# A change to a kernel

A Trainium2 kernel in Tile. Each change is traced through the code before it is run; then its result is given, and at the end why.

## The inputs

From the reference program:

~~~python
D_MODEL = 1024
BATCH = 1
SEQ = 256
DEPTH = 1
DEC_BATCH = 1
DEC_SEQ = 2048
PAST_LEN = 128
D_MIX = D_MODEL
HEAD_DIM = 64
N_Q_HEADS = (D_MIX // 2) // HEAD_DIM
N_KV_HEADS = 2
Q_PER_KV = N_Q_HEADS // N_KV_HEADS
D_ATTN = N_Q_HEADS * HEAD_DIM
D_KV = N_KV_HEADS * HEAD_DIM
D_LRU = D_MIX - D_ATTN
N_LRU_BLOCKS = 8
LRU_BLOCK = D_LRU // N_LRU_BLOCKS
LRU_C = 8.0
CONV_W = 4
CONV_PAD = (2, 1)
D_IN = D_ATTN + 2 * D_KV + 2 * D_LRU
D_FF = 4 * D_MODEL
GRID_W = 64
ROPE_HALF = HEAD_DIM // 2
ROPE_THETA = 10000.0
Q_BLOCK = 128
EPS = 1e-6
kernel_name = "hymba_rglru_axial_gqa_encoder"
_drawn_inputs = setup_inputs
def setup_inputs(seed: int = 0) -> dict:
    key = jax.random.key(seed)
    ks = jax.random.split(key, 20)
    f32 = jnp.float32
    def nrm(k, shape, scale):
        return jax.random.normal(k, shape, f32) * scale
    a0 = jax.random.uniform(ks[12], (DEPTH, 2, D_LRU), f32, minval=0.9, maxval=0.999)
    return {
        "x_prompt": nrm(ks[0], (BATCH, SEQ, D_MODEL), 1.0),
        "x_sample": nrm(ks[1], (DEC_BATCH, DEC_SEQ, D_MODEL), 1.0),
        "norm_mix_g": 1.0 + nrm(ks[2], (DEPTH, D_MODEL), 0.02),
        "w_in": nrm(ks[3], (DEPTH, D_MODEL, D_IN), D_MODEL ** -0.5),
        "q_norm_g": 1.0 + nrm(ks[4], (DEPTH, HEAD_DIM), 0.02),
        "k_norm_g": 1.0 + nrm(ks[5], (DEPTH, HEAD_DIM), 0.02),
        "conv_w": nrm(ks[6], (DEPTH, CONV_W, D_LRU), CONV_W ** -0.5),
        "conv_b": nrm(ks[7], (DEPTH, D_LRU), 0.01),
        "lru_wa": nrm(ks[8], (DEPTH, 2, N_LRU_BLOCKS, LRU_BLOCK, LRU_BLOCK), LRU_BLOCK ** -0.5),
        "lru_ba": nrm(ks[9], (DEPTH, 2, D_LRU), 0.01),
        "lru_wx": nrm(ks[10], (DEPTH, 2, N_LRU_BLOCKS, LRU_BLOCK, LRU_BLOCK), LRU_BLOCK ** -0.5),
        "lru_bx": nrm(ks[11], (DEPTH, 2, D_LRU), 0.01),
        "lru_lambda": jnp.log(a0) - jnp.log1p(-a0),
        "w_out": nrm(ks[13], (DEPTH, D_MIX, D_MODEL), D_MIX ** -0.5),
        "norm_mlp_g": 1.0 + nrm(ks[14], (DEPTH, D_MODEL), 0.02),
        "w_up": nrm(ks[15], (DEPTH, D_MODEL, D_FF), D_MODEL ** -0.5),
        "w_down": nrm(ks[16], (DEPTH, D_FF, D_MODEL), D_FF ** -0.5),
        "norm_final_g": 1.0 + nrm(ks[17], (D_MODEL,), 0.02),
    }
def setup_inputs(seed=0):
    import zlib
    import numpy as np
    out = dict(_drawn_inputs(seed))
    spreads = {}
    factors = {'norm_mix_g': 4.647,
     'q_norm_g': 8.0,
     'k_norm_g': 8.0,
     'lru_ba': 36.691,
     'lru_bx': 33.948,
     'norm_mlp_g': 10.885,
     'norm_final_g': 8.213,
     'conv_b': 6.241}
    for name, (base, spread) in spreads.items():
        noise = np.random.default_rng([zlib.crc32(name.encode()), seed]).standard_normal(out[name].shape)
        drawn = base * np.exp(spread * noise) if base else spread * noise
        out[name] = __import__('jax').numpy.asarray(drawn.astype(out[name].dtype))
    for name, factor in factors.items():
        out[name] = (out[name] * factor).astype(out[name].dtype)
    return out
~~~

## The kernel

This version passes the check below. Parts that the changes do not touch are left out, as marked.

~~~python
import itertools
import math
from contextlib import ExitStack
import numpy as np
import concourse.bass as bass
import concourse.tile as tile
from concourse import mybir
from concourse._compat import with_exitstack
from concourse.masks import make_identity
F32 = mybir.dt.float32
FR = mybir.dt.float32r
AF = mybir.ActivationFunctionType
ALU = mybir.AluOpType
AX = mybir.AxisListType
PSUM = bass.MemoryType.PSUM
P = 128
D = 1024
KC = D // P
SEQ = 256
DEC = 2048
T = SEQ + DEC
NT = 512
EPS = 1e-6
# ... lines 24 to 39 stand in the diff
V_QG, V_QGS, V_KG, V_KGS = 24, 25, 26, 27
V_CW, V_CB = 28, 44
V_BA, V_BX, V_LAM = 48, 56, 64
NV = 72
def f32(ap):
    return ap.bitcast(F32)
class Ticks:
    def __init__(self):
        self.active = []
    def spawn(self, g):
        self.active.append(g)
        return g
    def tick(self):
        for g in list(self.active):
            if next(g, self) is self:
                self.active.remove(g)
# ... lines 56 to 59 left out
def trunk(ctx, tc, xT, w_in, w_out, w_up, w_down, vecs, wa, wx, cos, sin, outT):
    nc = tc.nc
    mm = nc.tensor.matmul
    act = nc.scalar.activation
    tt = nc.vector.tensor_tensor
    stt = nc.vector.scalar_tensor_tensor
    ts = nc.vector.tensor_scalar
    gtt = nc.gpsimd.tensor_tensor
    scan = nc.vector.tensor_tensor_scan
    load = nc.sync.dma_start
    store = nc.sync.dma_start
    def loadr(out, src):
        load(f32(out), src)
    ticks = Ticks()
    tick, spawn = ticks.tick, ticks.spawn
    const = ctx.enter_context(tc.tile_pool(name="const", bufs=1))
    dram = ctx.enter_context(tc.tile_pool(name="dram", bufs=1, space=bass.MemoryType.DRAM))
    def dtile(shape, name):
        return dram.tile(shape, F32, name=name, tag=name)
    def ctile(shape, name, dt=F32):
        return const.tile(shape, dt, name=name, tag=name)
    vec = ctile([P, NV], "vec")
    load(vec, vecs)
    def vcol(i):
        return vec[:, i:i + 1]
    eps = ctile([P, 1], "eps")
# ... lines 86 to 88 left out
    ones_d = ctile([P, P], "ones_d")
    nc.vector.memset(ones_d, 1.0 / D)
    segs = [("p", 0, SEQ)] + [(f"s{i}", SEQ + NT * i, NT) for i in range(4)]
    k_d = {r: dtile([2, P, n], f"k_d{r}") for r, n in (("p", SEQ), ("s", DEC))}
    v_d = {r: dtile([P, n // P, 2, P], f"v_d{r}") for r, n in (("p", SEQ), ("s", DEC))}
    q_d = {r: dtile([4, 2, P, n], f"q_d{r}") for r, _, n in segs}
    a_d = {r: dtile([4, 2, P, n], f"a_d{r}") for r, _, n in segs}
    r_d = {r: dtile([4, 2, P, n], f"r_d{r}") for r, n in (("p", SEQ), ("s", DEC))}
    gel_d = {r: dtile([4, P, n], f"gel_d{r}") for r, n in (("p", SEQ), ("s", DEC))}
    sp_d = [[dtile([P, DEC], f"sp{i}_d{c}") for i in range(3)] for c in range(4)]
    x2_d = {r: dtile([8, P, n], f"x2_d{r}") for r, _, n in segs}
    class WStream:
# ... lines 101 to 109 left out
        def load(self, end):
            while self.at[0] < end:
                i = self.at[0]
                hi, _, first = self.saved[i]
                if first or hi is None:
                    self.f[i] = self._tile("wf", F32, i)
                    load(self.f[i], self.srcs[i])
                self.at[0] += 1
        def advance(self, now):
            self.load(min(now + self.ahead[0], len(self.srcs)))
            for st, a in list(enumerate(self.ahead))[1:]:
                while self.at[st] < min(now + a, len(self.srcs)):
                    i = self.at[st]
                    if i in self.kept:
                        tile_ = self.kept[i][st - 1]
                    else:
                        tile_ = self._tile(("wh", "wl")[st - 1], FR, i)
                    hi, lo, first = self.saved[i]
                    if st == 1:
                        self.h[i] = tile_
                        if i in self.f:
                            self.copy(i)(tile_, self.f[i])
                            if first and hi is not None:
                                store(hi, f32(tile_))
                        else:
                            loadr(tile_, hi)
                    else:
                        self.l[i] = tile_
                        f = self.f.pop(i, None)
                        if first:
                            self.sub(i)(tile_, f, f32(self.h[i]), op=ALU.subtract)
                            store(lo, f32(tile_))
                        else:
                            loadr(tile_, lo)
                    self.at[st] += 1
        def __getitem__(self, ik):
            i, k = ik
            s = slice(P * k, P * k + P)
            return self.h[i][:, s], self.l[i][:, s]
    def faster(g, every):
# ... lines 150 to 158 stand in the diff
        mm(ps, wh, xh, start=first, stop=False)
        mm(ps, wh, xl, start=False, stop=False)
        mm(ps, wl, xh, start=False, stop=last)
    def rsqrt_newton(ps, r, w, mul):
        act(r, ps, AF.Abs_reciprocal_sqrt, bias=eps)
# ... lines 164 to 172 stand in the diff
            keys += [("o", m + e, b) for b in range(2) for e in range(2)]
        keys += [(step, e) for step in up_down() for e in range(2)]
    srcs, saved, scratch = [], [], {}
    for key in keys:
        if key[0] == "i":
            w, e = w_in[key[1]], key[2]
        elif key[0] == "o":
# ... lines 180 to 183 left out
        srcs.append(halves(w)[e])
        first = key not in scratch
        if first:
            scratch[key] = [dtile([P, 512], f"w{t}_d{len(scratch)}") if t == "l" or key[0] == "i" else None
                            for t in ("h", "l")]
# ... lines 189 to 195 stand in the diff
    def mm_tile(name):
        return ps_m.tile([P, NT], F32, tag=next(banks[0]), name=name)
    half = []
    for i in range(2):
        o = ctile([P, P], f"ones_{i}", FR)
        nc.vector.memset(f32(o), 0.0)
        nc.vector.memset(f32(o[:, 64 * i:64 * i + 64]), 1.0)
        half.append(o)
# ... lines 204 to 206 left out
    def load_keys(r, k1, k2, o, n):
        for k, i in ((k1[0:64], 0), (k1[64:128], 1), (k2[0:64], 0)):
            loadr(k[:, :, o:o + n], k_d[r][i, :, o:o + n].rearrange("(a p) n -> p a n", a=2))
    def load_cat(r, t0, n, up):
        cat = []
        for i in range(4):
            c4 = up.tile([P, G, n], FR, tag=f"u{i % 2}", name=f"cat{i}")
            src = a_d[r][:, i] if i < 2 else r_d["p" if r == "p" else "s"][:, i - 2, :, t0:t0 + n]
            loadr(c4, src.rearrange("c p n -> p c n"))
            cat.append(c4)
        return cat
    with ExitStack() as c1:
        hp = c1.enter_context(tc.tile_pool(name="h1", bufs=2))
        cp = c1.enter_context(tc.tile_pool(name="c1", bufs=1))
        xs_ = right.enter_context(ExitStack())
        xp = xs_.enter_context(tc.tile_pool(name="x1", bufs=KC, side="right"))
        sb = c1.enter_context(tc.tile_pool(name="s1", bufs=1))
        sl = c1.enter_context(tc.tile_pool(name="sl1", bufs=2))
        lr = c1.enter_context(tc.tile_pool(name="lru", bufs=1))
        ps_a = c1.enter_context(tc.tile_pool(name="psa1", bufs=1, space=PSUM))
        ps_g = c1.enter_context(tc.tile_pool(name="psg1", bufs=3, space=PSUM))
        ones_h = cp.tile([P, P], F32, name="ones_h")
# ... lines 229 to 297 stand in the diff
        lam = vec[:, V_LAM:V_LAM + 8]
        lt = [ctile([P, 8], f"lt{i}") for i in range(5)]
        hrate = ctile([P, 8], "hrate")
        qrate = ctile([P, 8], "qrate")
        ts(lt[0], lam, -1.0, None, op0=ALU.mult)
        tt(lt[1], lt[0], lam, op=ALU.max)
        act(lt[1], lt[1], AF.Exp, scale=-1.0 / 16)
        for _ in range(4):
            tt(lt[1], lt[1], lt[1], op=ALU.mult)
        ts(lt[2], lt[1], 2.0, None, op0=ALU.add)
        nc.vector.reciprocal(lt[2], lt[2])
        tt(lt[1], lt[1], lt[2], op=ALU.mult)
        tt(lt[2], lt[1], lt[1], op=ALU.mult)
        ts(lt[3], lt[2], 1.0 / 17, 1.0 / 15, op0=ALU.mult, op1=ALU.add)
        for c in (13, 11, 9, 7, 5, 3, 1):
            tt(lt[3], lt[3], lt[2], op=ALU.mult)
            ts(lt[3], lt[3], 1.0 / c, None, op0=ALU.add)
        tt(lt[3], lt[3], lt[1], op=ALU.mult)
        ts(lt[4], lt[0], 0.0, None, op0=ALU.max)
        stt(out=lt[4], in0=lt[3], scalar=2.0, in1=lt[4], op0=ALU.mult, op1=ALU.add)
        ts(hrate, lt[4], -4.0, None, op0=ALU.mult)
        ts(qrate, lt[4], 2.0, None, op0=ALU.mult)
        hba = ctile([P, 16], "hba")
        ts(hba, vec[:, V_BA:V_BA + 16], 0.5, None, op0=ALU.mult)
        qkg = ctile([P, 4], "qkg")
# ... lines 323 to 329 stand in the diff
                for b in range(2):
                    store(wgf[64 * b:64 * b + 64, g, :, 64 * b:64 * b + 64],
                          src[:, 2 * c + b].rearrange("d i o -> i d o"))
            wgh = cp.tile([P, 2, 2, P], FR, tag="wgh", name="wgh", bufs=2)
# ... lines 334 to 378 stand in the diff
                load(sn[:, :pw], sin[:, p0:p0 + pw])
                q3, s3 = (t.rearrange("p (a m) -> p a m", m=pw) for t in (qq, sw[:, :w]))
                c3, n3 = (t[:, :pw].unsqueeze(1).to_broadcast([P, w // pw, pw]) for t in (ct, sn))
                stt(out=q3, in0=q3, scalar=g[:, 0:1], in1=c3, op0=ALU.mult, op1=ALU.mult)
# ... lines 383 to 407 stand in the diff
                nc.tensor.transpose(pt[:, i * P:(i + 1) * P], v[:, i * P:(i + 1) * P], ident)
            yield
            p4 = pt.rearrange("p (i f) -> p i f", f=P)
            for o in range(0, n // P, 2):
                vt = sl.tile([P, NT], FR, tag="xh", name="vt", bufs=2)
                vv = vt.rearrange("p (i k f) -> p i k f", i=2, k=2)
                for kv in range(2):
                    src = p4[:, o:o + 2, 64 * kv:64 * kv + 64]
                    hi = vv[:, :, kv, 64 - 64 * kv:128 - 64 * kv]
                    act(hi, src, AF.Copy)
                    tt(vv[:, :, kv, 64 * kv:64 * kv + 64], src, f32(hi), op=ALU.subtract)
                store(v_d[r][:, t0 // P + o:t0 // P + o + 2], f32(vv))
                yield
        def lru_gates(gates, xb, xc, gt, o, m, c):
            act(xc[:, o:o + m], xb[:, 0:m], AF.Identity, scale=vcol(V_CW + 4 * c), bias=vcol(V_CB + c))
            for j in range(1, 4):
                stt(out=xc[:, o:o + m], in0=xb[:, j:j + m], scalar=vcol(V_CW + 4 * c + j),
                    in1=xc[:, o:o + m], op0=ALU.mult, op1=ALU.add)
            xh = sl.tile([P, NT], FR, tag="xh", name="xh", bufs=2)
            act(xh[:, :m], xc[:, o:o + m], AF.Copy)
            xl = sl.tile([P, NT], FR, tag="xl", name="xl", bufs=2)
            gtt(xl[:, :m], xc[:, o:o + m], f32(xh[:, :m]), op=ALU.subtract)
            yield
            for d in range(2):
                for g in range(2):
                    ps = ps_g.tile([P, NT], F32, tag="g", name="ps_g")
                    mm3(ps[:, :m], gates[0][:, g, d, :], gates[1][:, g, d, :], xh[:, :m], xl[:, :m], True, True)
                    gi = 8 * g + 4 * d + c
# ... lines 436 to 442 stand in the diff
            s2 = lr.tile([P, 2, LW], F32, tag="s2", name="s2")
            sf, sb_ = s2[:, 0, :], s2[:, 1, :]
            left = {}
            for (xb, o, m, c) in pieces:
                if c not in gate_w:
                    while any(g in ticks.active for g in left.get(c - 2, ())):
                        yield
                    gate_w[c] = load_gates(c)
                g = lru_gates(gate_w[c], xb, xc, [[af, ab], [vf, vb]], o, m, c)
                next(g)
                convs[gen] -= 1
                left.setdefault(c, []).append(spawn(g))
                yield
            while any(g in ticks.active for l in left.values() for g in l):
                yield
            for (a, s, v, d) in ((af, sf, vf, 0), (ab, sb_, vb, 1)):
                for (o, m, c, _) in groups:
                    q = slice(4 * d + c, 4 * d + c + 1)
                    act(s[:, o:o + m], a[:, o:o + m], AF.Tanh, scale=qrate[:, q], bias=qrate[:, q])
                    act(a[:, o:o + m], a[:, o:o + m], AF.Exp, scale=hrate[:, q], bias=hrate[:, q])
                stt(out=v[:, :w], in0=v[:, :w], scalar=1.0, in1=xc[:, :w], op0=ALU.add, op1=ALU.mult)
            yield
            act(s2[:, :, :w], s2[:, :, :w], AF.Sqrt, scale=0.25)
            for (a, s, v) in ((af, sf, vf), (ab, sb_, vb)):
                stt(out=s[:, :w], in0=a[:, :w], scalar=1.0, in1=s[:, :w], op0=ALU.add, op1=ALU.mult)
                gtt(s[:, :w], s[:, :w], v[:, :w], op=ALU.mult)
            yield
            for (o, m, c, carry) in groups:
                scan(sf[:, o:o + m], af[:, o:o + m], sf[:, o:o + m], 0.0 if carry is None else carry,
                     op0=ALU.mult, op1=ALU.add)
# ... lines 473 to 479 stand in the diff
            for c in range(4):
                ge = sb.tile([P, NT], F32, tag="b", name="ge", bufs=3)
                load(ge[:, :SEQ], gel_d["p"][c])
                lru_out(sl, r_d["p"][c], ge[:, :SEQ], *[t[:, SEQ * c:SEQ * c + SEQ] for t in done], 0.0)
                yield
        def lru_sample(c, xb, hf, gen):
            gate_w.pop(c, None)
            mine = cuts[2:] if hf else cuts[:2]
            t0 = mine[0][0]
            n = sum(m for _, m in mine)
            done = []
            yield from lru([(xb[:, o - t0:], o - t0, m, c) for o, m in mine],
                           [(0, n, c, cfw[:, c:c + 1] if hf else None)], n, done, gen)
            if hf == 0:
                nc.vector.tensor_copy(cfw[:, c:c + 1], done[2][:, n - 1:n])
            for d, t in zip(sp_d[c], done):
# ... lines 496 to 501 left out
            rh = pool.tile([P, NT], FR, tag="xh", name="rh", bufs=2)
# ... lines 503 to 507 left out
        def attention_p(heads):
            def xa(name, dt=FR):
                return xp.tile([P, NT], dt, tag="xa", name=name)
            k1, k2, vv = [xp.tile([P, NT], FR, tag="xb", name=t) for t in ("k1p", "k2p", "vvp")]
# ... lines 512 to 517 left out
            for j in heads:
                o_sb = xp.tile([P, NT], F32, tag="xb", name="osbp")
                accs = []
                for kv in range(2):
                    rows = slice(64 * kv, 64 * kv + 64)
                    other = slice(64 - 64 * kv, 128 - 64 * kv)
                    qd, ql = xa("qdp"), xa("qlp")[0:65]
# ... lines 525 to 529 left out
                        s = ps_m.tile([P, NT], F32, tag="m2", name="s_mxp")
# ... lines 531 to 535 left out
                    pm = ps_m.tile([P, NT], F32, tag="m2", name="pmp")
# ... lines 537 to 540 left out
                    pfs, parts = [], []
                    for c in range(2):
                        ks = slice(c * P, (c + 1) * P)
                        s = ps_m.tile([P, NT], F32, tag="m2", name="s_tp")
                        mm(s, k1[:, kv, ks], qd, start=True, stop=False)
                        mm(s, k2[0:65, kv, ks], ql, start=False, stop=True)
                        pf = xa("pfp", F32)
# ... lines 548 to 556 left out
                    po = ps_m.tile([P, NT], F32, tag="m2", name="pop")
# ... lines 558 to 560 left out
                    act(sh[rows, :], po[other, :], AF.Copy)
                    tt(o_sb[rows, :], po[rows, :], sh[rows, :], op=ALU.add)
                    ah, al = [xp.tile([P, NT], FR, tag="xb", name=t) for t in ("ahp", "alp")]
                    act(ah, pfs[1], AF.Copy)
                    tt(al, pfs[1], f32(ah), op=ALU.subtract)
                    accs += [(half[kv], ah), (half[kv], al)]
                    yield
                pden = ps_m.tile([P, NT], F32, tag="m2", name="pdenp")
                for i, (hv, t) in enumerate(accs):
                    mm(pden, hv, t, start=i == 0, stop=i == 3)
                rc = xa("rcp", F32)
                nc.vector.reciprocal(rc, pden)
                gtt(o_sb, o_sb, rc, op=ALU.mult)
                yield
                oh, ol = xa("ohp"), xa("olp")
                act(oh, o_sb, AF.Copy)
# ... lines 577 to 583 stand in the diff
        queue = []
        closed = []
        def lru_worker():
            while queue or not closed:
                if queue:
# ... lines 589 to 644 stand in the diff
                    xs_.close()
                    u_p2 = right.enter_context(tc.tile_pool(name="up2", bufs=2, side="right"))
                    h_p2 = right.enter_context(tc.tile_pool(name="hp2", bufs=1, side="right"))
                    cat = load_cat("p", 0, SEQ, u_p2)
                if 6 <= m < 10:
                    c = m - 6
                    gen = 1 + c + 4 * hf
                    while convs.get(gen - 2):
                        tick()
                    xb = lr.tile([P, XW], F32, tag="xb", name="xb", bufs=2)
                    if hf == 0:
                        nc.vector.memset(xb[:, 0:2], 0.0)
                        off = 2
                    else:
                        nc.vector.tensor_copy(xb[:, 0:4], tail[:, c, :])
                        nc.vector.memset(xb[:, 1028:1029], 0.0)
# ... lines 661 to 681 stand in the diff
                    convs[gen] = 3 if hf else 2
# ... lines 683 to 696 stand in the diff
        banks[0] = itertools.cycle(("m0", "m1"))
        sm = c2.enter_context(tc.tile_pool(name="m2", bufs=1))
        kvp = c2.enter_context(tc.tile_pool(name="kv", bufs=1))
        qp = c2.enter_context(tc.tile_pool(name="q2", bufs=2))
        pp = c2.enter_context(tc.tile_pool(name="p2", bufs=3))
        sb = c2.enter_context(tc.tile_pool(name="s2", bufs=2))
        ps_s = c2.enter_context(tc.tile_pool(name="pss", bufs=2, space=PSUM))
        ps_x = c2.enter_context(tc.tile_pool(name="psx", bufs=1, space=PSUM))
        kv_s = [kvp.tile([P, 2, DEC], FR, tag="k1", name="k1"), kvp.tile([65, 2, DEC], FR, tag="k2", name="k2"),
                kvp.tile([P, DEC // P, 320], FR, tag="vv", name="vv2")]
# ... lines 707 to 717 left out
        for r, _, _ in segs[1:]:
# ... lines 719 to 725 left out
        def load_q(u):
            _, _, _, q, _, nj = units[u]
# ... lines 728 to 731 left out
        def load_ql(u):
            _, _, _, q, _, nj = units[u]
            ql = qp.tile([65, NT], FR, tag="ql", name="ql2")
# ... lines 735 to 737 left out
        def guard(u):
# ... lines 739 to 742 left out
            ql = load_ql(u)
# ... lines 744 to 762 left out
        def finish(u, accs, o_sb, sd):
            _, _, _, _, out, nj = units[u]
# ... lines 765 to 775 left out
            oh = sb.tile([P, NT], FR, tag="dh", name="oh", bufs=2)
            act(oh, o_sb, AF.Copy)
            ol = sb.tile([P, NT], FR, tag="dl", name="ol", bufs=2)
# ... lines 779 to 785 left out
        def combine(u, po, pq, acc):
# ... lines 787 to 789 left out
            if kv == 0:
                pair[:] = [sb.tile([P, NT], F32, tag="osb", name="osb", bufs=1),
                           sb.tile([P, NT], F32, tag="sd", name="sd", bufs=1), []]
# ... lines 793 to 799 left out
            ah = sb.tile([P, NT], FR, tag="dh", name="dh", bufs=2)
            act(ah, acc, AF.Copy)
            al = sb.tile([P, NT], FR, tag="dl", name="dl", bufs=2)
# ... lines 803 to 808 left out
        def attention():
# ... lines 810 to 813 left out
            for u, (kvt, nk, kv, _, _, _) in enumerate(units):
                nkc = nk // P
                k1, k2, vv = kvt
                qd, ql = qt.pop(u)
                g = guard(u + 1) if u + 1 < len(units) else iter(())
                acc = sb.tile([P, NT], F32, tag="acc2", name="acc2", bufs=2)
                po = ps_x.tile([P, NT], F32, tag="o", name="po")
                pq = ps_m.tile([P, NT], F32, tag="m2", name="pq")
# ... lines 822 to 836 left out
        def values(u, po, pq, acc, vv, kv, nkc, qd, ql, k1, k2):
            p = {}
            whole, part = 192 * kv, 64 + 64 * kv
            for c in range(nkc + LAG):
                if c < nkc:
                    ks = slice(c * P, (c + 1) * P)
# ... lines 843 to 900 left out
        def final(r, t0, n, ys, r2):
            acc = sm.tile([P, NT], F32, tag="accf", name="accf", bufs=1)
# ... lines 903 to 913 left out
            rr = sm.tile([P, NT], F32, tag="accf", name="r3", bufs=1)
# ... lines 915 to 943 left out
        def last_end(t0, s, ys, sums):
# ... lines 945 to 949 left out
            rr = sm.tile([P, NT], F32, tag="xr", name="rl", bufs=2)[:, s]
# ... lines 951 to 958 left out
        def mlp(r, t0, n, hp, up, yp, cat, last=False):
            hh = hp.tile([P, KC, n], FR, tag="hh", name="h2h")
            hl = hp.tile([P, KC, n], FR, tag="hl", name="h2l")
            acc = sm.tile([P, NT], F32, tag="r2", name="accm", bufs=1)
# ... lines 963 to 1005 left out
            if last:
                uh, ul = us[NG - 1]
                for o in range(0, n, n // 2):
                    s = slice(o, o + n // 2)
                    sq = sm.tile([P, NT], F32, tag="accf", name="sql", bufs=1)
# ... lines 1011 to 1022 left out
        def lru_back(ob):
            for c in range(4):
                init = 0.0
                for t0, m in reversed(cuts):
                    s = slice(t0, t0 + m)
                    ts_ = [ob.tile([P, NT], F32, tag=t, name=t, bufs=2)[:, :m] for t in ("ab", "ub", "hf", "ge")]
                    for d, t in zip(sp_d[c] + [gel_d["s"][c]], ts_):
                        load(t, d[:, s])
                    ab, ub, hf, ge = ts_
# ... lines 1032 to 1045 left out
        hp = c2.enter_context(tc.tile_pool(name="h2", bufs=1))
        yp = c2.enter_context(tc.tile_pool(name="y2", bufs=8))
        up = c2.enter_context(tc.tile_pool(name="u2", bufs=2))
        for b, (r, t0, n) in list(enumerate(segs))[1:]:
# ... lines 1050 to 1052 left out
        ticks.drain()
# ... lines 1054 to 1066 left out
def _constants():
    pos = np.arange(DEC)
# ... lines 1069 to 1106 left out
def kernel(**inputs):
# ... lines 1108 to 1112 left out
    for name in _INS:
        arrays[f"in_{name}_dram"] = lay[name]
        args.append(nc.dram_tensor(f"in_{name}_dram", lay[name].shape, mybir.dt.from_np(lay[name].dtype),
                                   kind="ExternalInput").ap())
    args.append(nc.dram_tensor("out_0_dram", (D, T), F32, kind="ExternalOutput").ap())
# ... lines 1118 to 1122 left out
~~~

## The check

Each version is built for the chip and then run in the instruction-level simulator with its race detector on. The run must end, and the outputs must be finite and agree with the reference within bounds. A version can fail by a data race, a semaphore race, a deadlock, NaN or inf, wrong values, a read of memory that it has not written, or a refusal by the build. The simulator fills memory that was never written with NaN and refuses most reads of bytes that still belong to an earlier tile. Tile gives a tile its slot at its first write; tiles of one tag take their slots in the order in which the code first writes them, while other ready work may be reordered; a deadlock over slots is found when the kernel is built.

## Change 1, to the kernel above

~~~diff
--- before.py
+++ after.py
@@ -24,16 +24,16 @@
 NFF = 32
 G = 4
 NG = NFF // G
-NORM_AT = 9
+RAW_AT = 13
 EVERY = 5
 LRU_EVERY = 1
 EVAC = 300
-ORDER_S = [6, 0, 2, 7, 13, 12, 8, 4, 1, 3, 11, 5, 9, 10]
-ORDER_T = [4, 5, 0, 6, 1, 10, 8, 2, 11, 7, 3, 12, 9, 13]
+ORDER_S = [0, 6, 1, 10, 7, 2, 11, 8, 3, 12, 9, 13, 4, 5]
+ORDER_T = [6, 4, 5, 7, 0, 1, 8, 2, 3, 9, 10, 11, 12, 13]
 AHEAD = [4, 3, 3]
 WBUFS = [3, 3, 3]
 POOL_SUB = 3
-PA_AT = [1, 1]
+PA_AT = 2
 PA_END = 12
 SWAP16 = [(i + 16) % 32 for i in range(32)]
 V_GMIX, V_GMLP, V_GFIN = 0, 8, 16
@@ -150,9 +150,9 @@
         for i, _ in enumerate(g):
             if i % (every + 1) != every:
                 yield
-    def evac(dst, src):
+    def evac(dst, src, r):
         with tc.high_priority(offset=EVAC):
-            act(dst, src, AF.Copy)
+            tt(dst, src, r, op=ALU.mult)
     def halves(src):
         return [src[:, 0:512], src[:, 512:1024]]
     def mm3(ps, wh, wl, xh, xl, first, last):
@@ -164,9 +164,8 @@
         mul(w, r, r, op=ALU.mult)
         stt(out=w, in0=ps, scalar=EPS, in1=w, op0=ALU.add, op1=ALU.mult)
         stt(out=r, in0=w, scalar=3.0, in1=r, op0=ALU.subtract, op1=ALU.mult)
-    order_p = [6, 7, 8, 9, 10, 11, 12, 13, 0, 1, 2, 3, 4, 5]
     order_s, order_t = ORDER_S, ORDER_T
-    keys = [("i", m, e) for m in order_p + order_s + order_t for e in range(2)]
+    keys = [("i", m, e) for m in order_s + order_t for e in range(2)]
     n1 = len(keys)
     for _ in segs:
         for m in range(0, KC, 2):
@@ -189,7 +188,7 @@
         saved.append((*scratch[key], first))
     nb = (len(srcs) - n1) // len(segs)
     wp = ctx.enter_context(tc.tile_pool(name="w", bufs=1))
-    ws = WStream(wp, srcs, saved, AHEAD, WBUFS, lambda i: nc.vector.tensor_copy if i < n1 else nc.scalar.copy,
+    ws = WStream(wp, srcs, saved, AHEAD, WBUFS, lambda i: nc.vector.tensor_copy if i < 6 else nc.scalar.copy,
                  lambda i: gtt if n1 <= i < n1 + nb and i % POOL_SUB else tt)
     ps_m = ctx.enter_context(tc.tile_pool(name="psm", bufs=1, space=PSUM))
     banks = [itertools.cycle(("m0", "m1", "m2"))]
@@ -229,69 +228,81 @@
         nc.vector.memset(ones_h, 0.0)
         nc.vector.memset(ones_h[0:64, 0:64], 1.0 / 64)
         nc.vector.memset(ones_h[64:128, 64:128], 1.0 / 64)
-        def load_x(t0, n, tag):
-            xs = []
+        def load_x(t0, n, xs):
             for k in range(KC):
-                x = xp.tile([P, NT], F32, tag=tag, name="x")
-                load(x[:, :n], xT[k * P:(k + 1) * P, t0:t0 + n])
-                xs.append(x)
+                load(xs[k], xT[k * P:(k + 1) * P, t0:t0 + n])
             return xs
-        def norm1(xs, n):
-            ps = ps_a.tile([P, 2, NT], F32, tag="st", name="ps_n")
-            if n == SEQ:
-                for k in range(KC):
-                    s = xs[k][:, SEQ:2 * SEQ]
-                    act(s, xs[k][:, :n], AF.Square)
-                    mm(ps[:, 0, :n], ones_d, s, start=k == 0, stop=k == KC - 1)
-            else:
-                yield from norm_acc(xs, n, ps)
-            yield
-            r = sb.tile([P, NT], F32, tag="acc", name="r1")
-            w = sb.tile([P, NT], F32, tag="sq", name="w1")
-            rsqrt_newton(ps[:, 0, :n], r[:, :n], w[:, :n], tt)
-            ts(r[:, :n], r[:, :n], -0.5, None, op0=ALU.mult)
-            yield
-            if n == SEQ:
-                return r
+        def x_tiles(tag):
+            return [xp.tile([P, NT], F32, tag=tag, name="x") for _ in range(KC)]
+        def split(xs, hh, hl):
             for k in range(KC):
-                gtt(xs[k][:, :n], xs[k][:, :n], r[:, :n], op=ALU.mult)
+                act(hh[k], xs[k], AF.Identity, scale=vcol(V_GMIX + k))
+                stt(out=hl[k], in0=xs[k], scalar=vcol(V_GMIX + k), in1=f32(hh[k]), op0=ALU.mult, op1=ALU.subtract)
                 if k % 2:
                     yield
-        def norm1_split(xs, n, out, r=None):
-            while not sets:
-                yield
-            sets.pop()
-            hh = hp.tile([P, KC, NT], FR, tag="hh", name="hh")
-            hl = hp.tile([P, KC, NT], FR, tag="hl", name="hl")
-            out.append((hh, hl))
-            for k in range(KC):
-                x = xs[k]
-                if r is not None:
-                    tt(x[:, :n], x[:, :n], r[:, :n], op=ALU.mult)
-                act(hh[:, k, :n], x[:, :n], AF.Identity, scale=vcol(V_GMIX + k))
-                stt(out=hl[:, k, :n], in0=x[:, :n], scalar=vcol(V_GMIX + k), in1=f32(hh[:, k, :n]),
-                    op0=ALU.mult, op1=ALU.subtract)
-        def norm_acc(xs, n, ps):
+        def squares(xs, n):
             acc = sb.tile([P, NT], F32, tag="acc", name="acc")
             for k in range(KC):
-                x = xs[k]
                 if k == 0:
-                    act(acc[:, :n], x[:, :n], AF.Square)
+                    act(acc[:, :n], xs[k], AF.Square)
                 else:
-                    s = sb.tile([P, NT], F32, tag="sq", name="sq")
-                    act(s[:, :n], x[:, :n], AF.Square)
+                    s = sb.tile([P, NT], F32, tag="b", name="sq", bufs=3)
+                    act(s[:, :n], xs[k], AF.Square)
                     gtt(acc[:, :n], acc[:, :n], s[:, :n], op=ALU.add)
                 if k % 2:
                     yield
+            return acc
+        def roots(acc, n, r):
+            ps = ps_a.tile([P, 2, NT], F32, tag="st", name="ps_n")
             mm(ps[:, 0, :n], ones_d, acc[:, :n], start=True, stop=True)
-        sets = [0, 1]
-        xs_p = load_x(0, SEQ, "xa")
+            yield
+            w = sb.tile([P, NT], F32, tag="b", name="w1", bufs=3)
+            rsqrt_newton(ps[:, 0, :n], r, w[:, :n], tt)
+            ts(r, r, -0.5, None, op0=ALU.mult)
+            yield
+        def r_tile():
+            return sb.tile([P, NT], F32, tag="r1", name="r1", bufs=2)
+        def h_tiles():
+            hs = [hp.tile([P, KC, NT], FR, tag=t, name=t) for t in ("hh", "hl")]
+            return [[h[:, k, :] for k in range(KC)] for h in hs]
+        LW = 1026
+        sets = []
+        h_p = [[], []]
+        for i in range(2):
+            for _ in range(KC // 2):
+                t = xp.tile([P, NT], FR, tag="xa", name="hp")
+                h_p[i] += [t[:, :SEQ], t[:, SEQ:]]
+        h_s, r_s = [], []
+        r_p = sb.tile([P, SEQ], F32, tag="rp", name="rp")
+        xs_p = []
+        for _ in range(2):
+            t = sb.tile([P, 1024], F32, tag="a", name="x_p", bufs=2)
+            xs_p += [t[:, SEQ * k:SEQ * k + SEQ] for k in range(4)]
+        load_x(0, SEQ, xs_p)
+        ws.load(2)
+        xs0 = load_x(SEQ, NT, x_tiles("xb"))
         ws.load(AHEAD[0])
-        h_p = []
-        def enter_p():
-            r = yield from norm1(xs_p, SEQ)
-            yield from norm1_split(xs_p, SEQ, h_p, r)
-        for _ in enter_p():
+        xs1 = []
+        for tag in ("xc", "af", "ab", "vf"):
+            t = lr.tile([P, LW], F32, tag=tag, name="x1")
+            xs1 += [t[:, :NT], t[:, NT:2 * NT]]
+        load_x(SEQ + NT, NT, xs1)
+        def start():
+            yield from split(xs_p, *h_p)
+            ws.advance(0)
+            acc = yield from squares(xs_p, SEQ)
+            h = h_tiles()
+            yield from split(xs0, *h)
+            h_s.append(h)
+            yield from roots(acc, SEQ, r_p)
+            h = h_tiles()
+            yield from split(xs1, *h)
+            h_s.append(h)
+            for xs in (xs0, xs1):
+                acc = yield from squares(xs, NT)
+                r_s.append(r_tile())
+                yield from roots(acc, NT, r_s[-1])
+        for _ in start():
             pass
         CUT = 1022
         cuts = [(0, NT), (NT, CUT - NT)] + [(CUT + 342 * i, 342) for i in range(3)]
@@ -323,7 +334,15 @@
         ts(qkg[:, 0:2], vec[:, V_QG:V_QG + 2], -0.0625, None, op0=ALU.mult)
         ts(qkg[:, 2:4], vec[:, V_KG:V_KG + 2], -0.5, None, op0=ALU.mult)
         ts(gfin, vec[:, V_GFIN:V_GFIN + 8], -0.5, None, op0=ALU.mult)
+        g_d = [[dtile([P, 512], f"g{t}_d{c}") for t in "hl"] for c in range(4)]
+        gate_split = set()
         def load_gates(c):
+            if c in gate_split:
+                parts = [cp.tile([P, 2, 2, P], FR, tag=t, name=t, bufs=2) for t in ("wgh", "wgl")]
+                for t, d in zip(parts, g_d[c]):
+                    loadr(t.rearrange("p g d n -> p (g d n)"), d)
+                return parts
+            gate_split.add(c)
             wgf = sl.tile([P, 512], F32, tag="gz", name="wgf", bufs=2).rearrange("p (g d n) -> p g d n", g=2, d=2)
             nc.vector.memset(wgf, 0.0)
             for g, src in enumerate((wa, wx)):
@@ -334,45 +353,44 @@
             act(wgh, wgf, AF.Copy)
             wgl = cp.tile([P, 2, 2, P], FR, tag="wgl", name="wgl", bufs=2)
             tt(wgl, wgf, f32(wgh), op=ALU.subtract)
+            for t, d in zip((wgh, wgl), g_d[c]):
+                store(d, f32(t).rearrange("p g d n -> p (g d n)"))
             return wgh, wgl
         def project(i, h, n):
             ps = mm_tile("ps_in")
             for k in range(KC):
-                mm3(ps[:, :n], *ws[2 * i + k // 4, k % 4], h[0][:, k, :n], h[1][:, k, :n], k == 0, k == KC - 1)
+                mm3(ps[:, :n], *ws[2 * i + k // 4, k % 4], h[0][k], h[1][k], k == 0, k == KC - 1)
                 if k == 3:
                     tick()
             tick()
             return ps
-        def do_gelu(dst, n, ps):
+        def do_gelu(dst, n, ps, r):
             y = sl.tile([P, NT], F32, tag="gy", name="gy", bufs=2)
             z = sl.tile([P, NT], F32, tag="gz", name="gz", bufs=2)
-            evac(y[:, :n], ps[:, :n])
-            act(z[:, :n], y[:, :n], AF.Square)
-            ts(z[:, :n], z[:, :n], 0.044715, 1.0, op0=ALU.mult, op1=ALU.add)
-            yield
-            gtt(z[:, :n], z[:, :n], y[:, :n], op=ALU.mult)
+            evac(y[:, :n], ps[:, :n], r)
+            act(z[:, :n], y[:, :n], AF.Square, scale=math.sqrt(0.044715))
+            yield
+            stt(out=z[:, :n], in0=z[:, :n], scalar=1.0, in1=y[:, :n], op0=ALU.add, op1=ALU.mult)
             yield
             act(z[:, :n], z[:, :n], AF.Tanh, scale=math.sqrt(2.0 / math.pi))
             yield
             stt(out=z[:, :n], in0=z[:, :n], scalar=1.0, in1=y[:, :n], op0=ALU.add, op1=ALU.mult)
             store(dst, z[:, :n])
-        def do_qk(q, g, n, m, pos, outs):
+        def do_qk(qs, g, m, pos, outs):
             ps = ps_a.tile([P, 2, NT], F32, tag="st", name="ps_q")
-            pf = ps.rearrange("p a n -> p (a n)")[:, :n]
-            for o in range(0, n, NT):
-                w = min(NT, n - o)
+            w = qs[0].shape[1]
+            pf = ps.rearrange("p a n -> p (a n)")[:, :w * len(qs)]
+            for i, qq in enumerate(qs):
                 s = sb.tile([P, NT], F32, tag="b", name="qs", bufs=3)
-                act(s[:, :w], q[:, o:o + w], AF.Square)
-                mm(pf[:, o:o + w], ones_h, s[:, :w], start=True, stop=True)
+                act(s[:, :w], qq, AF.Square)
+                mm(pf[:, w * i:w * i + w], ones_h, s[:, :w], start=True, stop=True)
             yield
             r = sb.tile([P, 1024], F32, tag="r", name="rq")
-            act(r[:, :n], pf, AF.Abs_reciprocal_sqrt, bias=eps)
-            for o in range(0, n, NT):
-                w = min(NT, n - o)
+            act(r[:, :w * len(qs)], pf, AF.Abs_reciprocal_sqrt, bias=eps)
+            for i, qq in enumerate(qs):
                 sw = sb.tile([P, NT], F32, tag="b", name="qsw", bufs=3)
-                qq = q[:, o:o + w]
                 nc.vector.stream_shuffle(sw[:, :w], qq, SWAP16)
-                p0, pw = pos + (o if m > SEQ else 0), min(m, w)
+                p0, pw = pos + (w * i if m > SEQ else 0), min(m, w)
                 ct = sb.tile([P, NT], F32, tag="ct", name="ct")
                 sn = sb.tile([P, NT], F32, tag="sn", name="sn")
                 load(ct[:, :pw], cos[:, p0:p0 + pw])
@@ -383,25 +401,23 @@
                 stt(out=s3, in0=s3, scalar=g[:, 1:2], in1=n3, op0=ALU.mult, op1=ALU.mult)
                 gtt(qq, qq, sw[:, :w], op=ALU.add)
                 t = sb.tile([P, NT], F32, tag="b", name="wq", bufs=3)
-                rr = r[:, o:o + w]
-                gtt(t[:, :w], rr, rr, op=ALU.mult)
-                stt(out=t[:, :w], in0=pf[:, o:o + w], scalar=EPS, in1=t[:, :w], op0=ALU.add, op1=ALU.mult)
+                rr = r[:, w * i:w * i + w]
+                act(t[:, :w], rr, AF.Square)
+                stt(out=t[:, :w], in0=pf[:, w * i:w * i + w], scalar=EPS, in1=t[:, :w], op0=ALU.add, op1=ALU.mult)
                 stt(out=rr, in0=t[:, :w], scalar=3.0, in1=rr, op0=ALU.subtract, op1=ALU.mult)
                 yield
-                tt(qq, qq, rr, op=ALU.mult)
-                for oo, ww, dh, dl in outs:
-                    if oo < o or oo >= o + w:
-                        continue
+                gtt(qq, qq, rr, op=ALU.mult)
+                for o, ww, dh, dl in outs[i]:
                     qh = sl.tile([P, NT], FR, tag="xh", name="qh", bufs=2)
-                    act(qh[:, :ww], q[:, oo:oo + ww], AF.Copy)
+                    act(qh[:, :ww], qq[:, o:o + ww], AF.Copy)
                     ql = sl.tile([P, NT], FR, tag="xl", name="ql", bufs=2)
-                    tt(ql[:, :ww], q[:, oo:oo + ww], f32(qh[:, :ww]), op=ALU.subtract)
+                    tt(ql[:, :ww], qq[:, o:o + ww], f32(qh[:, :ww]), op=ALU.subtract)
                     store(dh, f32(qh[:, :ww]))
                     store(dl, f32(ql[:, :ww]))
                 yield
-        def do_v(r, t0, n, ps):
+        def do_v(r, t0, n, ps, root):
             v = sl.tile([P, NT], F32, tag="gy", name="v", bufs=2)
-            evac(v[:, :n], ps[:, :n])
+            evac(v[:, :n], ps[:, :n], root)
             yield
             pt = ps_g.tile([P, NT], F32, tag="g", name="pt")
             for i in range(n // P):
@@ -436,7 +452,6 @@
                     act(gt[g][d][:, o:o + m], ps[:, :m], AF.Tanh, scale=0.5, bias=hba[:, gi:gi + 1])
                 yield
         gate_w = {}
-        LW = 1026
         convs = {}
         def lru(pieces, groups, w, done, gen):
             xc, af, ab, vf, vb = [lr.tile([P, LW], F32, tag=t, name=t) for t in ("xc", "af", "ab", "vf", "vb")]
@@ -473,7 +488,8 @@
             done += [ab, sb_, sf]
         def lru_prompt(xb):
             done = []
-            yield from lru([(xb[:, c, :], SEQ * c, SEQ, c) for c in range(4)],
+            gate_w.clear()
+            yield from lru([(xb[c], SEQ * c, SEQ, c) for c in range(4)],
                            [(SEQ * c, SEQ, c, None) for c in range(4)], 4 * SEQ, done, 0)
             while len(gelus["p"]) < 4 or any(g in ticks.active for g in gelus["p"]):
                 yield
@@ -577,7 +593,7 @@
                 tt(ol, o_sb, f32(oh), op=ALU.subtract)
                 for i, t in enumerate((oh, ol)):
                     store(a_d["p"][j:j + 2, i].rearrange("j p n -> p j n"), f32(t).rearrange("p (j n) -> p j n", j=2))
-        XW = 4 * (SEQ + 3)
+        XW = 1036
         gelus = {"p": [], "s": []}
         tail = ctile([P, 4, 4], "tail")
         cfw = ctile([P, 4], "cfw")
@@ -589,56 +605,43 @@
                     yield from queue.pop(0)
                 yield
         spawn(lru_worker())
-        h_s = []
-        xs0 = load_x(SEQ, NT, "xb")
-        xs1 = load_x(SEQ + NT, NT, "xa")
-        def norms(items):
-            for xs in items:
-                yield from norm1(xs, NT)
-            for xs in items:
-                yield from norm1_split(xs, NT, h_s)
-        spawn(norms([xs0, xs1]))
-        xb = lr.tile([P, XW], F32, tag="xb", name="xb_p", bufs=2)
-        xb4 = xb.rearrange("p (c n) -> p c n", c=4)
-        nc.vector.memset(xb4[:, :, 0:2], 0.0)
-        nc.vector.memset(xb4[:, :, SEQ + 2:SEQ + 3], 0.0)
-        qs = sb.tile([P, 1024], F32, tag="a", name="q_p", bufs=2)
-        for i, m in enumerate(order_p):
-            ws.advance(2 * i)
-            ps = project(i, h_p[0], SEQ)
-            if 6 <= m < 10:
-                evac(xb4[:, m - 6, 2:2 + SEQ], ps[:, :SEQ])
-                if m == 9:
-                    convs[0] = 4
-                    queue.append(lru_prompt(xb4))
-            elif m >= 10:
-                gelus["p"].append(spawn(do_gelu(gel_d["p"][m - 10], SEQ, ps)))
-            elif m < 4:
-                evac(qs[:, SEQ * m:SEQ * m + SEQ], ps[:, :SEQ])
-                if m == 3:
-                    spawn(do_qk(qs, qkg[:, 0:2], 1024, SEQ, 0,
-                                [(SEQ * j, SEQ, q_d["p"][j, 0], q_d["p"][j, 1]) for j in range(4)]))
-            elif m == 4:
-                ks = sb.tile([P, 1024], F32, tag="a", name="k_p", bufs=2)
-                evac(ks[:, :SEQ], ps[:, :SEQ])
-                spawn(do_qk(ks, qkg[:, 2:4], SEQ, SEQ, 0, [(0, SEQ, k_d["p"][0], k_d["p"][1])]))
-            else:
-                spawn(do_v("p", 0, SEQ, ps))
-        sets.append(0)
+        def enter(xs, t):
+            while not sets:
+                yield
+            sets.pop(0)
+            h = h_tiles()
+            yield from split(xs, *h)
+            h_s.append(h)
+            acc = yield from squares(xs, NT)
+            r = r_tile()
+            yield from roots(acc, NT, r)
+            r_s.append(r)
+        entering = []
+        def enter_all():
+            while len(h_s) < 4:
+                while not entering:
+                    yield
+                xs, t = entering.pop(0)
+                yield from enter(xs, t)
+        spawn(enter_all())
+        xb_p, q_p, qk_p = [], [], []
+        pa = None
         for hf in range(2):
+            tiles = [("s", 2 * hf, NT * 2 * hf), ("s", 2 * hf + 1, NT * (2 * hf + 1))]
+            if hf == 0:
+                tiles = [("p", None, 0)] + tiles
             for ii, m in enumerate((order_s, order_t)[hf]):
-                i = len(order_p) + hf * len(order_s) + ii
+                i = hf * len(order_s) + ii
+                end = ii == len(order_s) - 1
                 ws.advance(2 * i)
-                if hf == 0 and ii == NORM_AT:
-                    while pa in ticks.active:
+                if hf == 0 and ii == RAW_AT:
+                    while convs.get(0, 1) or any(g in ticks.active for g in qk_p):
                         tick()
-                    banks[0] = itertools.cycle(("m0", "m1", "m2"))
-                    nxt = [load_x(SEQ + NT * t, NT, tag) for t, tag in ((2, "xb"), (3, "xa"))]
-                    spawn(norms(nxt))
-                if ii == PA_AT[hf]:
+                    entering.append((load_x(SEQ + 2 * NT, NT, x_tiles("xb")), 2))
+                if hf == 1 and ii == PA_AT:
                     banks[0] = itertools.cycle(("m0", "m1"))
-                    pa = spawn(attention_p([2 * hf]))
-                if hf and ii == PA_END:
+                    pa = spawn(attention_p([0, 2]))
+                if hf == 1 and ii == PA_END:
                     while pa in ticks.active:
                         tick()
                     banks[0] = itertools.cycle(("m0", "m1", "m2"))
@@ -661,21 +664,56 @@
                         off = 4
                 if m <= 4:
                     qs = sb.tile([P, 1024], F32, tag="a", name="qk", bufs=2)
-                for t in range(2):
-                    t0 = 1024 * hf + NT * t
-                    while len(h_s) <= 2 * hf + t:
+                for r, t, t0 in tiles:
+                    if t is None:
+                        ps = project(i, h_p, SEQ)
+                        root = r_p
+                        if 6 <= m < 10:
+                            x = xp.tile([P, NT], F32, tag="xb", name="xb_p")
+                            xb_p.append(x)
+                            nc.vector.memset(x[:, 0:2], 0.0)
+                            nc.vector.memset(x[:, SEQ + 2:SEQ + 3], 0.0)
+                            evac(x[:, 2:2 + SEQ], ps[:, :SEQ], root)
+                            if len(xb_p) == 4:
+                                convs[0] = 4
+                                queue.append(lru_prompt(xb_p))
+                        elif m >= 10:
+                            gelus["p"].append(spawn(do_gelu(gel_d["p"][m - 10], SEQ, ps, root)))
+                        elif m == 5:
+                            spawn(do_v("p", 0, SEQ, ps, root))
+                        elif m == 4:
+                            k = xp.tile([P, NT], F32, tag="xb", name="k_p")[:, :SEQ]
+                            evac(k, ps[:, :SEQ], root)
+                            qk_p.append(spawn(do_qk([k], qkg[:, 2:4], SEQ, 0, [[(0, SEQ, k_d["p"][0], k_d["p"][1])]])))
+                        else:
+                            if m % 2 == 0:
+                                q_p.append(xp.tile([P, NT], F32, tag="xb", name="q_p"))
+                            o = SEQ * (m % 2)
+                            evac(q_p[-1][:, o:o + SEQ], ps[:, :SEQ], root)
+                            if m == 3:
+                                qk_p.append(spawn(do_qk(q_p, qkg[:, 0:2], SEQ, 0,
+                                                        [[(SEQ * e, SEQ, *[q_d["p"][2 * j + e, z] for z in range(2)])
+                                                          for e in range(2)] for j in range(2)])))
+                        if end:
+                            entering.append((load_x(SEQ + 3 * NT, NT, x_tiles("xa")), 3))
+                        continue
+                    while len(h_s) <= t:
                         tick()
-                    ps = project(i, h_s[2 * hf + t], NT)
-                    if ii == len(order_s) - 1:
+                    ps = project(i, h_s[t], NT)
+                    if end:
                         sets.append(t)
+                    while len(r_s) <= t:
+                        tick()
+                    root = r_s[t]
+                    o = NT * (t % 2)
                     if 6 <= m < 10:
-                        evac(xb[:, off + NT * t:off + NT * t + NT], ps)
+                        evac(xb[:, off + o:off + o + NT], ps, root)
                     elif m >= 10:
-                        spawn(do_gelu(gel_d["s"][m - 10, :, t0:t0 + NT], NT, ps))
+                        spawn(do_gelu(gel_d["s"][m - 10, :, t0:t0 + NT], NT, ps, root))
                     elif m == 5:
-                        spawn(do_v("s", t0, NT, ps))
+                        spawn(do_v("s", t0, NT, ps, root))
                     else:
-                        evac(qs[:, NT * t:NT * t + NT], ps)
+                        evac(qs[:, o:o + NT], ps, root)
                 if 6 <= m < 10:
                     if hf == 0:
                         nc.vector.tensor_copy(tail[:, c, :], xb[:, 2 + 1020:2 + 1024])
@@ -683,14 +721,13 @@
                     queue.append(lru_sample(c, xb, hf, gen))
                 elif m <= 4:
                     outs = []
-                    for t in range(2):
+                    for _, t, t0 in tiles[-2:]:
                         if m == 4:
-                            t0 = 1024 * hf + NT * t
-                            outs.append((NT * t, NT, k_d["s"][0, :, t0:t0 + NT], k_d["s"][1, :, t0:t0 + NT]))
+                            outs.append([(0, NT, k_d["s"][0, :, t0:t0 + NT], k_d["s"][1, :, t0:t0 + NT])])
                         else:
-                            outs.append((NT * t, NT, q_d[f"s{2 * hf + t}"][m, 0], q_d[f"s{2 * hf + t}"][m, 1]))
+                            outs.append([(0, NT, q_d[f"s{t}"][m, 0], q_d[f"s{t}"][m, 1])])
                     g = qkg[:, 2:4] if m == 4 else qkg[:, 0:2]
-                    spawn(do_qk(qs, g, 1024, 1024, 1024 * hf, outs))
+                    spawn(do_qk([qs[:, :NT], qs[:, NT:]], g, 1024, 1024 * hf, outs))
         closed.append(True)
         ticks.drain()
     with ExitStack() as c2:
~~~

### Trace

1. Hunks in order.
 - Constants: `RAW_AT`, `ORDER_S`, `ORDER_T`, `PA_AT`.
 - `evac` becomes a Vector multiply by `r`.
 - `keys` loses `order_p`; `copy` uses Vector only for `i < 6`.
 - norm1 code becomes `split`, `squares`, `roots`, `start`, with prompt operands in tag "xa", x1 in "xc/af/ab/vf", and new tags "r1", "rp".
 - `load_gates` caches its split in DRAM `g_d`.
 - `project`, `do_gelu`, `do_qk`, `do_v` take lists and a root.
 - `lru_prompt` clears `gate_w`; `XW = 1036`.
 - The prompt loop is folded into half 0; `enter_all` makes tiles 2 and 3.
 - Sample indices become global `t`.

2. Arithmetic. Is normalising after the projection equal to normalising before? `split` forms x·g as hi and lo, and `roots` gives one value per token on every partition, because `ones_d` is 1/D everywhere. Newton gives (w−3)·r, then −0.5. Each projected column is scaled by its own token's root, so linearity closes it. GELU: `Square` with scale √0.044715, then (z+1)·y, is y+0.044715y³. The same.

3. Operands of `evac`: one PSUM input, one SBUF input, Vector engine. The Trainium skill's PSUM page allows at most one tensor input from PSUM on VectorE, which holds here. The new `gtt(qq, qq, rr)` is all SBUF. The `act(t, rr, Square)` also is. Legal.

4. Who writes the first operands? `xs_p` is two "a" tiles cut into eight 256-column slices; xs0 is eight "xb" tiles; xs1 is four lru tiles of 1026 columns cut at 512 and 1024. `load_x` fills all of them. `start()` is run to exhaustion, so every reader of the three sets is traced before "a", "xb" or the lru tags are asked for again. Eight "xa" tiles hold `h_p`, four per part, two chunks each.

5. Weights: 28 keys for half 0 are first uses and write scratch; `ORDER_T` indices 28 to 55 reload those. `ws.load(4)` asks for a fourth "wf" with three slots, ahead of xs1's loads. Its release needs the copy and subtract of index 0, which read only wf0 and its hi tile. No cycle. The `kept` definition is left out.

6. Tag "xb", eight slots. Prompt requests: q_p at m=0 and m=2, xb_p at m=6..9, k_p at m=4, seven tiles. At ii=13 eight more are asked for x2. The line `while convs.get(0, 1) or any(g in ticks.active for g in qk_p)` runs until the prompt convolutions and both prompt qk generators are traced. Can that wait never end? Queue: sample 0, 1, 2, prompt, sample 3. m=9 comes at ii=10, so `convs[0]` is 4 by then, and the worker reaches it. The prompt's own wait for gelus needs m=10..13, at ii 3, 6, 9, 11. It ends.

7. Tag "xa": x3 is asked for only after `project(i, h_p, SEQ)` at the last ii, so the last h_p read is traced. `attention_p` starts at half 1, ii=2. By then ii=0 has required `len(h_s)` and `len(r_s)` of 4, so x2 and x3 have no reader left to trace. Attention's "xb" peak is k1, k2, vv plus o_sb plus four ah/al, eight; for head 2 the last five can be reused, since k1, k2, vv stay alive to their last read.

8. `hh`/`hl`, two slots. `sets` is empty at first; 0 is appended after `project(i, h_s[0])` of ii=13, then 1. `enter` for tile 2 pops one and writes a slot whose last read is traced. `entering` holds tile 2 before tile 3. `len(h_s)` reaches 4 by ticking alone.

9. "r1", two slots. The last reader of r_s[0] is the lazy `do_v` of tile 0. Could tile 2's root be written first? `enter` needs four yields in `split` and four in `squares` before `r_tile()`; the `do_v` evacuation runs in the next tick. Tile 3's root comes later still. Closed.

10. Overlap of `do_qk` on the one-slot "st", "r", "ct", "sn" tags. Two-part `do_qk` traces its last work at its fifth `next`. At ii=8 the prompt q generator is spawned, two sample projections give four ticks, then the sample one is spawned; the next tick finishes the first before starting the second. Half 1 has m=0, 1 adjacent (ii 4, 5) and m=2, 3 adjacent (ii 7, 8): four ticks between, the same exact fit. `roots` on "st" runs in `start()` or before the end of half 1's ii=0, where no `do_qk` remains: the k one from ii=12 reaches its fifth call while tile 1 is projected, and `enter` has only begun its split.

11. Projection banks. A lazy evacuation is traced at the next projection's `k == 3` tick, and adjacent projections use different tags. At ii=2 `banks` restarts at m0, but the previous m=4 evacuated at once. At `PA_END` the last bank was m1 (pairs since ii=2), so m0 is safe.

12. Gates. Each sample pops its own c; the prompt clears all, loads c=0, 1, and waits on `left.get(c - 2)` before c=2, 3. Stale entries 0, 1 and 2 left after the prompt are popped by half 1. `g_d` is stored before c enters its second load, in the same layout `p (g d n)`, and Tile orders DRAM tiles.

13. Prompt indices: x columns 0:2 and 258 are zeroed, 2:258 evacuated, and reads reach column 259 exclusive. q_p[j] columns 256e go to `q_d["p"][2j+e]`. With w=512 and m=256, `pw` is 256 and position stays 0. Sample x2 and x3 start at SEQ+1024 and SEQ+1536, with `t0` matching. `off + o` uses t % 2.

14. Space in phase 1, bytes per partition, with 32-byte padding: const about 2848, w 18432, h1 65536, c1 8704, x1 32768, s1 29760 (8192+6144+4096+2048+2048+2048+4096+1024, and 64 for `mxp`), sl 16384, lru 37184. Sum 211616 against the about 208 KiB of the SBUF page. It fits by about 1.2 KiB if left-out lines add no large tile; growth is 3072 (r1 and rp in, sq out).

15. Weighing. No printed access lacks a writer, and no tag order closes a cycle. The riskiest new access is the reuse of "xb" for x2 over prompt tiles, closed by the `RAW_AT` wait. The tight places are SBUF space and the four-tick fit of `do_qk`. The forecast is a pass, with a space refusal as the main remaining doubt.

Verdict before the run: it passes the check (chance of passing: 80 in 100).

### Result

The version passed the check. It also gave the right result on a Trainium2 chip.

## Why change 1 passed

A near version deadlocked:

~~~text
DeadlockException: Deadlock detected!
Tile x_2799 (needed by I-2807, InstDMACopy from kernel.py::233) is waiting for a slot of tag 'xa' of pool 'x1' (bufs=8); all of that tag's slots are held by hp_348, hp_349, hp_350, hp_351, hp_352, hp_353, hp_354, hp_355.
Tile wgh_1562 (needed by I-1563, InstActivation from kernel.py::353) is waiting for a slot of tag 'wgh' (without tag= or offset=, a tile's tag is its name) of pool 'c1' (bufs=2); all of that tag's slots are held by wgh_1227, wgh_893.
[cut]
~~~

From that version to this one (the hunks that bear on the fault; 4 others are left out):

~~~diff
--- before.py
+++ after.py
@@ -25,9 +25,9 @@
 G = 4
 NG = NFF // G
-RAW_AT = 11
+RAW_AT = 13
 EVERY = 5
 LRU_EVERY = 1
 EVAC = 300
-ORDER_S = [0, 6, 1, 7, 2, 8, 3, 9, 4, 5, 10, 11, 12, 13]
+ORDER_S = [0, 6, 1, 10, 7, 2, 11, 8, 3, 12, 9, 13, 4, 5]
 ORDER_T = [6, 4, 5, 7, 0, 1, 8, 2, 3, 9, 10, 11, 12, 13]
 AHEAD = [4, 3, 3]
@@ -489,4 +489,5 @@
         def lru_prompt(xb):
             done = []
+            gate_w.clear()
             yield from lru([(xb[c], SEQ * c, SEQ, c) for c in range(4)],
                            [(SEQ * c, SEQ, c, None) for c in range(4)], 4 * SEQ, done, 0)
@@ -635,4 +636,6 @@
                 ws.advance(2 * i)
                 if hf == 0 and ii == RAW_AT:
+                    while convs.get(0, 1) or any(g in ticks.active for g in qk_p):
+                        tick()
                     entering.append((load_x(SEQ + 2 * NT, NT, x_tiles("xb")), 2))
                 if hf == 1 and ii == PA_AT:
~~~

The near version broke on the two-slot tag "wgh". The worker runs samples 0 and 1, whose gates fill both slots, then sample 2, then the prompt. In the near version `gate_w` still held entries 0 and 1 when the prompt began, so `if c not in gate_w` was false and the prompt's matmuls read those same tiles. Both slots then stayed held until the prompt, while sample 2 needed a third "wgh" first, and the prompt's work comes after sample 2 on one-slot tags such as "xc". The message shows that state: `wgh_1562` waiting for a slot held by `wgh_1227` and `wgh_893`, likely sample 2 against samples 1 and 0.

`gate_w.clear()` makes the prompt load its own gates, so a sample's gate tiles have their last reader inside that sample: `lru` waits for all its gate generators to leave `ticks.active`. Each slot can then be freed for the next.

The message also lists `x_2799` on tag "xa", held by `hp_348` to `hp_355`. That is likely downstream: prompt projections that had not finished. The new `while convs.get(0, 1) ...` wait and the later `RAW_AT` keep the "xb" load behind the prompt convolution reads; whether `gate_w.clear()` alone would suffice is not run. The deciding rule, a slot kept until its tile's last reader, is seen in the message.

The trace in hindsight. Step 12 touched the deciding line ("the prompt clears all, loads c=0, 1") but did not work out why the clear is needed: without it the two "wgh" slots stay held across sample 2. Step 15 instead ranked the "xb" reuse as riskiest. Recounted and right: 28 keys per half, seven prompt "xb" tiles, the five calls of a two-part `do_qk`, 211616 bytes against about 208 KiB. The result settles the space doubt of step 14 and the four-tick fit of step 10. Steps 5, 7 and 14 rested partly on left-out lines: `kept` and `_tile`, attention's other tiles, and the unseen constants.

To carry over. When work is reordered so that a later generator can find cached tiles in a dict, check that each cached tile's last reader comes before the next request that needs its slot, or at least does not depend on work that waits for that request.
